# A change to a kernel

A Trainium2 kernel in raw Bass. Each change is traced through the code before it is run; then its result is given, and at the end why.

## The inputs

From the reference program:

~~~python
D_MODEL = 1024
BATCH = 1
SEQ = 1024
DEPTH = 1
DEC_BATCH = 1
DEC_SEQ = 512
PAST_LEN = 128
PLE_DIM = 256
ATTN_WIDTH = D_MODEL // 2
LRU_WIDTH = D_MODEL - ATTN_WIDTH
N_HEADS = 8
HEAD_V = ATTN_WIDTH // N_HEADS
HEAD_QK = HEAD_V // 2
ATTN_SCALE = HEAD_QK ** -0.5
Q_BLOCK = 128
N_BUCKETS = 32
MAX_DIST = 128
LRU_BLOCKS = 8
LRU_BW = LRU_WIDTH // LRU_BLOCKS
LRU_C = 8.0
CONV_W = 4
CONV_LEFT = 2
IN_COLS = 4 * ATTN_WIDTH + 2 * LRU_WIDTH
EPS = 1e-6
kernel_name = "hybrid_diffattn_rglru_encoder"
_drawn_inputs = setup_inputs
def setup_inputs(seed: int = 0) -> dict:
    key = jax.random.key(seed)
    ks = jax.random.split(key, 32)
    f32 = jnp.float32
    nrm = lambda k, s, sc: jax.random.normal(k, s, f32) * sc
    a0 = jax.random.uniform(ks[20], (DEPTH, 2, LRU_WIDTH), f32, 0.9, 0.999)
    s0 = a0 ** (1.0 / LRU_C)
    lru_lambda = jnp.log(s0) - jnp.log1p(-s0)
    return {
        "x_prompt": nrm(ks[0], (BATCH, SEQ, D_MODEL), 1.0),
        "x_sample": nrm(ks[1], (DEC_BATCH, DEC_SEQ, D_MODEL), 1.0),
        "p_prompt": nrm(ks[2], (DEPTH, BATCH, SEQ, PLE_DIM), 1.0),
        "p_sample": nrm(ks[3], (DEPTH, DEC_BATCH, DEC_SEQ, PLE_DIM), 1.0),
        "g_norm": 1.0 + nrm(ks[4], (DEPTH, D_MODEL), 0.02),
        "w_in": nrm(ks[5], (DEPTH, D_MODEL, IN_COLS), D_MODEL ** -0.5),
        "q_norm": 1.0 + nrm(ks[6], (DEPTH, HEAD_QK), 0.02),
        "k_norm": 1.0 + nrm(ks[7], (DEPTH, HEAD_QK), 0.02),
        "lam_q1": nrm(ks[8], (DEPTH, HEAD_QK), 0.1),
        "lam_k1": nrm(ks[9], (DEPTH, HEAD_QK), 0.1),
        "lam_q2": nrm(ks[10], (DEPTH, HEAD_QK), 0.1),
        "lam_k2": nrm(ks[11], (DEPTH, HEAD_QK), 0.1),
        "sub_norm": 1.0 + nrm(ks[12], (DEPTH, HEAD_V), 0.02),
        "rel_bias": nrm(ks[13], (N_BUCKETS, N_HEADS), 0.5),
        "conv_w": nrm(ks[14], (DEPTH, CONV_W, LRU_WIDTH), CONV_W ** -0.5),
        "conv_b": nrm(ks[15], (DEPTH, LRU_WIDTH), 0.01),
        "w_a": nrm(ks[16], (DEPTH, 2, LRU_BLOCKS, LRU_BW, LRU_BW), LRU_BW ** -0.5),
        "b_a": nrm(ks[17], (DEPTH, 2, LRU_WIDTH), 0.1),
        "w_x": nrm(ks[18], (DEPTH, 2, LRU_BLOCKS, LRU_BW, LRU_BW), LRU_BW ** -0.5),
        "b_x": nrm(ks[19], (DEPTH, 2, LRU_WIDTH), 0.1),
        "lru_lambda": lru_lambda,
        "w_out": nrm(ks[21], (DEPTH, ATTN_WIDTH + LRU_WIDTH, D_MODEL), (ATTN_WIDTH + LRU_WIDTH) ** -0.5),
        "w_ple": nrm(ks[22], (DEPTH, PLE_DIM, D_MODEL), PLE_DIM ** -0.5),
        "w_pg": nrm(ks[23], (DEPTH, D_MODEL, D_MODEL), D_MODEL ** -0.5),
        "g_ple": 1.0 + nrm(ks[24], (DEPTH, D_MODEL), 0.02),
    }
def setup_inputs(seed=0):
    import zlib
    import numpy as np
    out = dict(_drawn_inputs(seed))
    spreads = {}
    factors = {'g_norm': 4.446,
     'q_norm': 8.0,
     'k_norm': 8.0,
     'lam_q1': 5.955,
     'lam_k1': 8.0,
     'lam_q2': 2.747,
     'lam_k2': 4.581,
     'sub_norm': 31.708,
     'b_a': 7.87,
     'b_x': 6.099,
     'g_ple': 34.016,
     'conv_b': 5.393}
    for name, (base, spread) in spreads.items():
        noise = np.random.default_rng([zlib.crc32(name.encode()), seed]).standard_normal(out[name].shape)
        drawn = base * np.exp(spread * noise) if base else spread * noise
        out[name] = __import__('jax').numpy.asarray(drawn.astype(out[name].dtype))
    for name, factor in factors.items():
        out[name] = (out[name] * factor).astype(out[name].dtype)
    return out
~~~

## The kernel

This version passes the check below. Parts that the changes do not touch are left out, as marked.

~~~python
from contextlib import ExitStack
import numpy as np
import concourse.bass as bass
from concourse import mybir
F32 = mybir.dt.float32
F32R = mybir.dt.float32r
ALU = mybir.AluOpType
ACT = mybir.ActivationFunctionType
AX = mybir.AxisListType
ds = bass.ds
P = 128
D = 1024
KC = D // P
LONG, SHORT = 1024, 512
T = LONG + SHORT
NT = T // P
NB = T // 512
HEADS, HV, HQ = 8, 64, 32
A = HEADS * HV
W = D - A
LC = W // P
PLE = 256
PC = PLE // P
# ... lines 24 to 45 left out
def encoder_layer(nc, x, x_t, p_in, g_norm, w_in, w_cols, norms, lams, rel_bias, onehot, chan, w_a, w_x,
                  w_out, w_ple, w_pg, g_ple, out):
    ctx = ExitStack()
    def sem(name):
        return ctx.enter_context(nc.semaphore(name))
    def dram(name, shape, dt):
        return nc.dram_tensor(name, shape, dt, kind="Internal").ap()
    z_ch = dram("z_ch", [13 * P, T], F32)
# ... lines 54 to 56 left out
    hpart = dram("hpart", [T, D], F32)
    h_tok = dram("h_tok", [T, D], F32)
    o_tok = dram("o_tok", [T, A], F32)
    line_d = dram("line_d", [HEADS, LINE], F32)
    with ctx:
        def sb(name, shape, dt=F32, at=ctx):
            return at.enter_context(nc.sbuf_tensor(name, shape, dt))
        def psum(name, shape, dt=F32, at=ctx):
            return at.enter_context(nc.psum_tensor(name, shape, dt))
        ident = sb("ident", [P, P])
        neghalf = sb("neghalf", [P, 16])
# ... lines 68 to 75 left out
        sums = sb("sums", [P, 5, 2])
        alias = ExitStack()
# ... lines 78 to 83 left out
        alias = ExitStack()
# ... lines 85 to 89 left out
        alias = ExitStack()
# ... lines 91 to 93 left out
        alias = ExitStack()
# ... lines 95 to 103 left out
        alias = ExitStack()
# ... lines 105 to 107 left out
        alias = ExitStack()
# ... lines 109 to 112 left out
        row = sb("row", [P, T], F32, phase1)
# ... lines 114 to 128 left out
        alias = ExitStack()
# ... lines 130 to 144 left out
        alias = ExitStack()
# ... lines 146 to 159 left out
        wa_lo = sb("wa_lo", [P, LC, D], F32R)
# ... lines 161 to 165 left out
        mse = sb("mse", [P, 8])
# ... lines 167 to 184 left out
        alias = ExitStack()
# ... lines 186 to 189 left out
        wl_hi = sb("wl_hi", [P, LC, D], F32R, phase2)
        alias = ExitStack()
# ... lines 192 to 202 left out
        def put(name, offset, shape, dt=F32):
            return nc.alloc_sbuf_tensor_at(name, shape, dt, offset=offset)
        KB = 1024
        WEIGHTS_A, MIX_IN, E_REGION, V_REGION, O_REGION, RAW, LRU_W = 2496, 37600, 50144, 115680, 132064, 163808, 196576
        wg_hi = put("wg_hi", E_REGION, [P, KC, D], F32R)
        h_sb = put("h_sb", E_REGION + 32 * KB, [P, 4, D])
        t1_raw = put("t1_raw", E_REGION + 48 * KB, [P, LC, 512])
        t1_lo = put("t1_lo", E_REGION + 48 * KB, [P, LC, 512], F32R)
# ... lines 211 to 230 stand in the diff
        m_lo = [put(f"m_lo{s}", O_REGION + (26 + 2 * s) * KB, [P, LC, P], F32R) for s in range(2)]
        sg = [put(f"sg{r}", WEIGHTS_A + 4 * KB * r, [P, D]) for r in range(2)]
        e_sb = put("e_sb", WEIGHTS_A + 8 * KB, [P, 2, D])
        e_junk = put("e_junk", WEIGHTS_A + 28 * KB, [P, D])
        gpB = put("gpB", MIX_IN, [P, D])
        p_sb = put("p_sb", MIX_IN + 4 * KB, [P, 2, PC, P])
        p_hi = put("p_hi", MIX_IN + 6 * KB, [P, 2, PC, P], F32R)
        p_lo = put("p_lo", MIX_IN + 8 * KB, [P, 2, PC, P], F32R)
# ... lines 239 to 253 left out
        TOP, BOTTOM, LEFT, RIGHT = slice(0, LC), slice(LC, KC), slice(0, H1), slice(H1, D)
# ... lines 255 to 259 left out
        pp2 = ExitStack()
        s_ps = psum("s_ps", [P, 2, LONG], F32, pp2)
        w_ps = psum("w_ps", [P, LONG // P, P], F32, pp2)
# ... lines 263 to 268 stand in the diff
        alias = ExitStack()
        hq_ps = psum("hq_ps", [P, 2, 512], F32, alias)
        alias.close()
# ... lines 272 to 278 left out
        x_in = [sem(f"x_in{s}") for s in range(4)]
# ... lines 280 to 307 left out
        o_st = [sem(f"o_st{s}") for s in range(2)]
        mf_in = [sem(f"mf_in{s}") for s in range(2)]
        f_mm = sem("f_mm"); hp_done = sem("hp_done"); hp_out = [sem(f"hp_out{s}") for s in range(2)]
        wo_in = [sem(f"wo_in{s}") for s in range(3)]
# ... lines 312 to 330 stand in the diff
                return 832
            long_now = STEPS[n][2] == 1
            long_next = STEPS[min(n + 2, NSTEP - 1)][2] == 1
# ... lines 334 to 353 left out
        def halves_out(n):
# ... lines 355 to 366 stand in the diff
        def e_bank(r):
            return e_ps if r else h_ps
# ... lines 369 to 427 left out
        STEPS = [(2 * h + u, h, u, qt) for h, u in BLOCKS for qt in range(UNITS[u][0] // P)]
        FIRST = [STEPS.index((2 * h + u, h, u, 0)) for h, u in BLOCKS]
        NSTEP = len(STEPS)
        @block.sync
        def _(sp):
# ... lines 433 to 602 left out
            def store_o(u, i):
                n_tok, first = UNITS[u]
                sp.wait_ge(o_done, 4 * i + 3 + u)
                sp.dma_start(o_tok[first:first + n_tok, ds(P * i, P)].rearrange("(t p) c -> p t c", p=P),
                             O_at[i % 2][:, first // P:(first + n_tok) // P, :]).then_inc(o_st[i % 2], 16)
# ... lines 608 to 619 left out
            def load_mf(t):
                if t >= 2:
                    sp.wait_ge(f_mm, 2 * (t - 1))
                for part in range(2):
                    sp.dma_start(mf[t % 2][:, part, :, :].bitcast(F32),
                                 mix_t[part, :, t * P:(t + 1) * P].rearrange("(k p) t -> p k t", p=P)
                                 ).then_inc(mf_in[t % 2], 16)
            def store_hp(j):
                sp.wait_ge(hp_done, j + 1)
                sp.dma_start(hpart[j // 2 * P:(j // 2 + 1) * P, j % 2 * 512:(j % 2 + 1) * 512], hp[:, j % 2, :]
                             ).then_inc(hp_out[j % 2], 16)
                if j % 2 and j // 2 + 2 < NT:
                    load_mf(j // 2 + 2)
# ... lines 633 to 649 left out
            for n in range(NSTEP - 8):
# ... lines 651 to 673 left out
                if u and qt == 3 and head % 2 and head + 1 < HEADS:
                    store_o(0, head // 2)
# ... lines 676 to 704 stand in the diff
                if g:
                    sp.wait_ge(fin["p_lo"], 2 * g - r)
                sp.dma_start(p_sb[:, r, :, :], p_in[:, t * P:(t + 1) * P].rearrange("(k p) t -> p k t", p=P)
                             ).then_inc(fin[f"p_in{r}"], 16)
# ... lines 709 to 715 stand in the diff
                        sp.wait_ge(fin["y_half"], 2 * r + b + 1)
                        sp.dma_start(out[t * P:(t + 1) * P, c], e_sb[:, r, c]).then_inc(fin[f"y_out{r}"], 16)
            sp.wait_ge(o_mm, 36)
            sp.wait_ge(o_st[0], 16 * 4)
# ... lines 720 to 722 left out
            load_x_again(0)
            store_hp(IN_STEPS - 3)
            store_o(0, HEADS // 2 - 1)
# ... lines 726 to 771 stand in the diff
                    load_p(g + 1, 0)
                for r in (1, 0) if g < LAST else (0, 1):
# ... lines 774 to 779 left out
        def _(gp):
# ... lines 781 to 892 left out
            def o_scale(n):
                gp.wait_ge(fin["o_red"], n + 1)
                gp.tensor_scalar(mso[:, n % 2, :], sso[:, n % 2, :], 1.0 / HV, EPS, ALU.mult, ALU.add
                                 ).then_inc(fin["o_ms"], 1)
# ... lines 897 to 925 stand in the diff
            def sums_low(g):
# ... lines 927 to 933 left out
            def e_scale(g, r):
                k = 2 * g + 2 - r
                gp.wait_ge(fin["esq"], k)
                gp.tensor_scalar(mse[:, r:r + 1], sse[:, r:r + 1], 1.0 / D, EPS, ALU.mult, ALU.add
                                 ).then_inc(fin["ems"], 1)
                gp.wait_ge(fin["ems"], START["ems"] + k)
                gp.tensor_tensor(rse[:, r:r + 1], mse[:, r:r + 1], neghalf[:, 0:1], ALU.pow).then_inc(fin["ers"], 1)
            def add_h(g, r):
                gp.wait_ge(fin["t_done"], 2 * g + 2 - r)
                gp.tensor_tensor(e_sb[:, r, :], e_sb[:, r, :], h_sb[:, slot_of(g, r), :], ALU.add
                                 ).then_inc(fin["y_done"], 1)
            p_low(0, 1)
            p_low(0, 0)
            sums_low(0)
            sum_low(0, 4, s4_raw, s4)
            for g in range(LAST):
# ... lines 950 to 962 left out
                gp.tensor_tensor(rse[:, r:r + 1], mse[:, r:r + 1], neghalf[:, 0:1], ALU.pow).then_inc(fin["ers"], 1)
        @block.scalar
        def _(act):
# ... lines 966 to 1180 left out
            def half_out(j):
                act.wait_ge(f_mm, j + 1)
                if j >= 2:
                    act.wait_ge(hp_out[j % 2], 16 * (j // 2))
                act.activation(hp[:, j % 2, :], half_bank(j), ACT.Copy).then_inc(hp_done, 1)
# ... lines 1186 to 1211 left out
            def mix_high(n):
                act.wait_ge(fin["mixed"], n + 1)
                if n == 1:
                    act.wait_ge(o_tr, 2 * HEADS)
                if n >= 2:
                    act.wait_ge(fin["h_mm"], n - 1)
                act.activation(m_hi[n % 2][:], mr[:], ACT.Copy).then_inc(fin["m_hi"], 1)
# ... lines 1219 to 1225 left out
            def scale_o(n):
                act.wait_ge(fin["o_rs"], n + 1)
                act.wait_ge(fin["o_tr"], n)
                for h in range(HEADS):
# ... lines 1230 to 1268 stand in the diff
                    act.wait_ge(fin["o_norm"], NT)
                else:
                    act.wait_ge(fin["s_lo"], 4 * g)
                act.activation(a21_raw[:], t_ps[:, 0, :, :], ACT.Copy).then_inc(fin["t_act"], 1)
# ... lines 1273 to 1279 left out
            def a22_high(g):
                act.wait_ge(fin["s_sum"], START["s_sum"] + 4 * g + 3)
                if g:
                    act.wait_ge(fin["g_mm"], START["g_mm"] + step_of("p4", g - 1))
                else:
                    act.wait_ge(fin["h_done"], NT)
                act.activation(a22[0][:], t_ps[:, 0, :, :], ACT.Copy).then_inc(fin["t_act"], 1)
# ... lines 1287 to 1293 stand in the diff
                if g:
                    act.wait_ge(fin["g_mm"], START["g_mm"] + step_of(product_before, g - 1))
                else:
                    act.wait_ge(fin["h_mm"], NT)
                    act.wait_ge(fin["h_done"], NT - 1)
                act.activation(pair[0][:], raw[:], ACT.Copy).then_inc(fin["s_hi"], 1)
            def p_high(g, r):
                act.wait_ge(fin[f"p_in{r}"], START[f"p_in{r}"] + 16 * g + 16)
                if g:
                    act.wait_ge(fin["e_mm"], 2 * g - r)
                act.activation(p_hi[:, r, :, :], p_sb[:, r, :, :], ACT.Copy).then_inc(fin["p_hi"], 1)
# ... lines 1305 to 1328 stand in the diff
            sum_high(0, 2, s1_raw, s1, "p5")
            sum_high(0, 3, s2_raw, s2, "p6")
            a22_high(0)
            a12_high(0)
            sum_high(0, 4, s4_raw, s4, "p3")
# ... lines 1334 to 1340 stand in the diff
                act.activation(at, at, ACT.Sigmoid).then_inc(fin["sig"], 1)
            def left_sigmoid(g):
# ... lines 1343 to 1353 stand in the diff
            for g in range(PAIRS):
                if g:
                    gate_sigmoid(g - 1, 3, sg[0][:, LEFT])
# ... lines 1357 to 1385 left out
        def _(dve):
# ... lines 1387 to 1685 left out
            def o_gate(n):
                dve.wait_ge(fin["o_tr"], n + 1)
                dve.wait_ge(fin["g_in"], 16 * n + 16)
                if n:
                    dve.wait_ge(fin["m_lo"], n)
                dve.scalar_tensor_tensor(out=mr[:].rearrange("p a b -> p (a b)"),
                                         in0=t_ps[:, n % 2, :, :].rearrange("p a b -> p (a b)"),
                                         scalar=gains[:, 2:3], in1=Gt[:].rearrange("p a b -> p (a b)"),
                                         op0=ALU.mult, op1=ALU.mult).then_inc(fin["mixed"], 1)
            def mix_low(n):
                dve.wait_ge(fin["m_hi"], n + 1)
                dve.tensor_tensor(m_lo[n % 2][:], mr[:], m_hi[n % 2][:].bitcast(F32), ALU.subtract
# ... lines 1698 to 1742 stand in the diff
            o_normalise(1)
            heads_scaled(2 * HEADS - 1)
            mean_square(2)
            for n in range(NT):
                if n + 1 < NT:
                    o_gate(n + 1)
                if n:
                    add_x(n - 1)
                if n + 1 < NT:
# ... lines 1752 to 1759 stand in the diff
                if g:
                    dve.wait_ge(fin["s_lo"], 4 * g)
                minus(s3_raw[:], t_ps[:, 1, :, :], a21_raw[:], fin["s_sum"])
# ... lines 1763 to 1767 left out
                dve.tensor_tensor(s1_raw[:], t_ps[:, 0, :, :], a21_raw[:], ALU.add).then_inc(fin["s_sum"], 1)
# ... lines 1769 to 1783 left out
                dve.tensor_tensor(at, ps, at, ALU.add).then_inc(fin["c_add"], 1)
# ... lines 1785 to 1828 left out
                dve.tensor_tensor(e_sb[:, r, c], e_sb[:, r, c], gpB[:, c], ALU.mult).then_inc(fin["t_done"], 1)
# ... lines 1830 to 1851 left out
            half_gain(4, 1, LEFT)
            dve.wait_ge(fin["t_done"], 2 * LAST + 4)
            last_sum(1)
# ... lines 1855 to 1866 stand in the diff
            def spread_row(b):
                pe.wait_ge(x_rs, 3 * b + 2)
                for j in range(4):
                    mm = pe.transpose(uT_ps[:, b, j * P:(j + 1) * P],
# ... lines 1871 to 2025 left out
            def values(n, part=None):
# ... lines 2027 to 2037 left out
                for k in ks:
                    for j in range(2):
                        mm = pe.matmul(o_ps[HV * j:HV * j + HV, 0, pair * P:(pair + 1) * P],
# ... lines 2041 to 2044 left out
            def heads_back(blk):
                pe.wait_ge(oT_done, blk + 1)
                for pair in range(UNITS[blk % 2][0] // P // 2):
                    mm = pe.transpose(o_ps[:, 0, pair * P:(pair + 1) * P], oT_sb[:, pair * P:(pair + 1) * P],
                                      ident[:])
                mm.then_inc(o_tr, 1)
            def half_product(f):
                j, k = f // 4, f % 4
                t, c = j // 2, slice(j % 2 * 512, (j % 2 + 1) * 512)
                if k == 0:
# ... lines 2055 to 2061 stand in the diff
                if f < 4:
                    pe.wait_ge(wl_lo_done, k + 1)
                hi, lo = mf[t % 2][:, 0, k, :], mf[t % 2][:, 1, k, :]
# ... lines 2065 to 2071 stand in the diff
                return [EARLY + n // 2] if n in (0, 2) else []
            pe.wait_ge(qlo_done, 2 * NT)
            for n in range(NSTEP):
# ... lines 2075 to 2095 left out
            def turn_o(n):
                pe.wait_ge(fin["o_norm"], n + 1)
                if n >= 2:
                    pe.wait_ge(fin["mixed"], n - 1)
                for c in range(LC):
# ... lines 2101 to 2116 stand in the diff
            def half_tile(j):
                for f in range(4 * j, 4 * j + 4):
                    half_product(f)
            def second_tile():
                half_tile(IN_STEPS + 1)
                turn_o(1)
# ... lines 2123 to 2129 stand in the diff
                    mm = pe.transpose(t_ps[:, bank, k, :], h_sb[:, slot, first + k * P:first + (k + 1) * P], ident[:])
                mm.then_inc(fin["h_tr"], 1)
# ... lines 2132 to 2149 left out
            def gate_part(dst, pair, high, low, start):
                for k in range(LC):
# ... lines 2152 to 2154 left out
                    mm = pe.matmul(dst, pair[1][:, k, :], high[:, k, :], start=False, stop=k == LC - 1,
                                   skip_group_check=True)
                mm.then_inc(fin["g_mm"], 1)
            def p1(g):
                pe.wait_ge(fin["t_dve"], 3 * g + 1)
                if g:
# ... lines 2161 to 2167 stand in the diff
                if g:
# ... lines 2169 to 2175 stand in the diff
                pe.wait_ge(fin["cp"], START["cp"] + 3 * g + 1)
                if g == 0:
                    pe.wait_ge(fin["w_lo"], 5)
# ... lines 2179 to 2182 left out
            def p3(g):
                pe.wait_ge(fin["s_lo"], 4 * g + 4)
                pe.wait_ge(fin["cp"], START["cp"] + 3 * g + 2)
                gate_part(right_ps[:], s4, wg_hi[:, BOTTOM, RIGHT], wg_lo[:, BOTTOM, RIGHT], False)
            def p4(g):
# ... lines 2188 to 2194 stand in the diff
                pe.wait_ge(fin["c_add"], START["c_add"] + 3 * g + 2)
                gate_part(right_ps[:], a12[g % 2], wg_hi[:, BOTTOM, LEFT], wg_lo[:, BOTTOM, LEFT], True)
            def embedding(g, r):
                if g == 0:
# ... lines 2199 to 2205 stand in the diff
                                                      for k in range(PC)])
                mm.then_inc(fin["e_mm"], 1)
            pe.wait_ge(sb_done, 2 * NSTEP)
            turn_o(0)
            values(NSTEP - 2)
            half_tile(IN_STEPS)
# ... lines 2212 to 2225 stand in the diff
            turn_a12(0)
            for g in range(PAIRS):
# ... lines 2228 to 2288 left out
~~~

## The check

Each version is built for the chip and then run in the instruction-level simulator with its race detector on. The run must end, and the outputs must be finite and agree with the reference within bounds. A version can fail by a data race, a semaphore race, a deadlock, NaN or inf, wrong values, a read of memory that it has not written, or a refusal by the build. The simulator fills memory that was never written with NaN and refuses most reads of bytes that still belong to an earlier tile.

## Change 1, to the kernel above

~~~diff
--- before.py
+++ after.py
@@ -211,20 +211,20 @@
         t1_hi = put("t1_hi", E_REGION + 56 * KB, [P, LC, 512], F32R)
         wg_raw = put("wg_raw", RAW, [P, KC, D])
         wg_lo = put("wg_lo", RAW, [P, KC, D], F32R)
-        t2_hi = put("t2_hi", LRU_W, [P, LC, 512], F32R)
-        t2_raw = put("t2_raw", LRU_W + 8 * KB, [P, LC, 512])
-        t2_lo = put("t2_lo", LRU_W + 8 * KB, [P, LC, 512], F32R)
+        t2_hi = put("t2_hi", V_REGION, [P, LC, 512], F32R)
+        t2_raw = put("t2_raw", V_REGION + 8 * KB, [P, LC, 512])
+        t2_lo = put("t2_lo", V_REGION + 8 * KB, [P, LC, 512], F32R)
         t4_hi = put("t4_hi", LRU_W + 16 * KB, [P, LC, 512], F32R)
         t4_raw = put("t4_raw", LRU_W + 24 * KB, [P, LC, 512])
         t4_lo = put("t4_lo", LRU_W + 24 * KB, [P, LC, 512], F32R)
-        wp_hi = put("wp_hi", V_REGION, [P, PC, D], F32R)
-        wp_raw = put("wp_raw", V_REGION + 8 * KB, [P, PC, D])
-        wp_lo = put("wp_lo", V_REGION + 8 * KB, [P, PC, D], F32R)
+        wp_hi = put("wp_hi", LRU_W, [P, PC, D], F32R)
+        wp_raw = put("wp_raw", LRU_W + 8 * KB, [P, PC, D])
+        wp_lo = put("wp_lo", LRU_W + 8 * KB, [P, PC, D], F32R)
         o_in = [put(f"o_in{s}", O_REGION + 2 * KB * s, [P, A]) for s in range(2)]
         O_sq = put("O_sq", O_REGION + 4 * KB, [P, A])
         O_n = put("O_n", O_REGION + 6 * KB, [P, A])
         hp_sb = put("hp_sb", O_REGION + 8 * KB, [P, 2, D])
-        x_rd = put("x_rd", O_REGION + 16 * KB, [P, D])
+        x_rd = [put("x_rd0", O_REGION + 16 * KB, [P, D]), put("x_rd1", MIX_IN + 8 * KB, [P, D])]
         mr = put("mr", O_REGION + 20 * KB, [P, LC, P])
         Gt = put("Gt", O_REGION + 22 * KB, [P, 4, P])
         m_hi = [put("m_hi0", O_REGION + 24 * KB, [P, LC, P], F32R), put("m_hi1", 35264, [P, LC, P], F32R)]
@@ -263,6 +263,9 @@
         o_ps = psum("o_ps", [P, 2, 512], F32, pp2)
         pp2.close()
         pp3 = ExitStack()
+        alias = ExitStack()
+        all_ps = psum("all_ps", [P, 8, 512], F32, alias)
+        alias.close()
         h_ps = psum("h_ps", [P, 2, 512], F32, pp3)
         t_ps = psum("t_ps", [P, 2, LC, P], F32, pp3)
         right_ps = psum("right_ps", [P, 512], F32, pp3)
@@ -312,19 +315,24 @@
         wo_hi_done = sem("wo_hi_done"); wl_lo_done = sem("wl_lo_done"); wa_lo_done = sem("wa_lo_done")
         wg_in = [sem(f"wg_in{s}") for s in range(2)]
         wp_in = sem("wp_in"); wp_hi_done = sem("wp_hi_done"); wp_lo_done = sem("wp_lo_done")
+        SEQ = [0, 1, 8, 2, 9, 3, 10, 4, 11, 5, 6, 7]
+        WHOLE = [SEQ.index(t) for t in range(8, NT)]
+        HALF = [i for i in range(NT) if i not in WHOLE]
+        IN_DRAM = NT - 4
         fin = {k: sem(f"f_{k}") for k in (
             "o_in0", "o_in1", "o_sq", "o_red", "o_ms", "o_inv", "o_rs", "o_norm", "o_tr",
-            "g_in", "mixed", "m_hi", "m_lo", "hp_in0", "hp_in1", "x_in", "x_sum", "h_mm", "h_done",
-            "h_out0", "h_out1", "w_sum", "w_lo", "p_hi", "p_lo",
+            "g_in", "mixed", "m_hi", "m_lo", "hp_in0", "hp_in1", "x_in0", "x_in1", "x_sum", "h_mm", "h_done",
+            "h_out0", "h_out1", "w_hi", "w_sum", "w_lo", "p_hi", "p_lo",
             "t_act", "t_dve", "s_hi", "s_lo", "sig",
-            "e_mm", "e_done", "esq", "t_done", "y_done", "y_half", "y_out0", "y_out1")}
-        SECOND = {"h_in0": ("hp_in0", 8 * NT),
-                  "h_in1": ("hp_in1", 8 * NT), "ems": ("o_ms", NT), "ers": ("o_rs", NT), "h_tr": ("o_tr", NT),
-                  "g_mm": ("h_mm", NT), "cp": ("m_hi", NT), "c_add": ("h_done", NT), "s_sum": ("mixed", NT)}
+            "e_mm", "esq", "t_done", "y_half", "y_out0", "y_out1")}
+        SECOND = {"h_in0": ("hp_in0", 16 * 4),
+                  "h_in1": ("hp_in1", 16 * 4), "ems": ("o_ms", NT), "ers": ("o_rs", NT), "h_tr": ("o_tr", NT),
+                  "g_mm": ("h_mm", NT), "cp": ("m_hi", NT), "c_add": ("h_done", NT), "s_sum": ("mixed", NT),
+                  "y_done": ("x_sum", len(HALF)), "e_done": ("m_lo", NT)}
         START = {name: value for name, (_, value) in SECOND.items()}
         fin.update({name: fin[first] for name, (first, _) in SECOND.items()})
-        fin.update(w_hi=wp_hi_done, w_lo_gp=wp_lo_done, p_in0=wo_in[1], p_in1=wo_in[2])
-        START.update(w_hi=PC, w_lo_gp=PC, p_in0=16 * LC // 2, p_in1=16 * LC // 2)
+        fin.update(p_in0=wo_in[1], p_in1=wo_in[2])
+        START.update(p_in0=16 * LC // 2, p_in1=16 * LC // 2)
         block = ctx.enter_context(nc.Block())
         def split_at(n):
             if n >= NSTEP - 3:
@@ -355,12 +363,16 @@
             return sum(half_out_at(j) for j in range(n))
         IN_STEPS = 16
         def half_bank(j):
-            return o_ps[:, 1, :] if j < IN_STEPS or j % 2 else right_ps[:]
-        def mix_bank(n):
-            return hq_ps if n % 2 else h_ps
+            return o_ps[:, 1, :] if j < IN_STEPS else mix_bank(SEQ.index(j // 2))[:, j % 2, :]
+        def mix_bank(i):
+            if i < 3:
+                return (h_ps[:], hq_ps[:], all_ps[:, 4:8:3, :])[i]
+            return h_ps[:] if i % 2 else hq_ps[:]
         ORDER = [PAIRS - 2, PAIRS - 1] + list(range(PAIRS - 2))
         LAST = PAIRS - 1
         def tile_of(g, r):
+            return SEQ[2 * ORDER[g] + r]
+        def place_of(g, r):
             return 2 * ORDER[g] + r
         def slot_of(g, r):
             return 2 * (g % 2) + r
@@ -676,29 +688,37 @@
             def load_o(n):
                 if n >= 2:
                     sp.wait_ge(fin["o_norm"], n - 1)
-                sp.dma_start(o_in[n % 2][:], o_tok[n * P:(n + 1) * P, :]).then_inc(fin[f"o_in{n % 2}"], 16)
+                t = SEQ[n]
+                sp.dma_start(o_in[n % 2][:], o_tok[t * P:(t + 1) * P, :]).then_inc(fin[f"o_in{n % 2}"], 16)
             def load_mix(n):
                 if n:
                     sp.wait_ge(fin["mixed"], n)
-                sp.dma_start(Gt[:], z_ch[P:, n * P:(n + 1) * P].rearrange("(c r p) t -> p c r t", r=3, p=P)[:, :, 2, :]
+                t = SEQ[n]
+                sp.dma_start(Gt[:], z_ch[P:, t * P:(t + 1) * P].rearrange("(c r p) t -> p c r t", r=3, p=P)[:, :, 2, :]
                              ).then_inc(fin["g_in"], 16)
-            def load_hp(n):
+            def load_hp(k):
+                t = SEQ[HALF[k]]
+                if k >= 2:
+                    sp.wait_ge(fin["h_done"], HALF[k - 2] + 1)
+                for b in range(2):
+                    sp.wait_ge(hp_out[b], 16 * t + 16)
+                sp.dma_start(hp_sb[:, k % 2, :], hpart[t * P:(t + 1) * P, :]).then_inc(fin[f"hp_in{k % 2}"], 16)
+            def load_x_again(n):
+                t = SEQ[n]
                 if n >= 2:
-                    sp.wait_ge(fin["h_done"], n - 1)
-                for b in range(2):
-                    sp.wait_ge(hp_out[b], 16 * n + 16)
-                sp.dma_start(hp_sb[:, n % 2, :], hpart[n * P:(n + 1) * P, :]).then_inc(fin[f"hp_in{n % 2}"], 16)
-            def load_x_again(n):
-                if n:
-                    sp.wait_ge(fin["x_sum"], n)
-                sp.dma_start(x_rd[:], x[n * P:(n + 1) * P, :]).then_inc(fin["x_in"], 16)
+                    if n - 2 in HALF:
+                        sp.wait_ge(fin["x_sum"], HALF.index(n - 2) + 1)
+                    else:
+                        sp.wait_ge(fin["h_done"], n - 1)
+                sp.dma_start(x_rd[n % 2][:], x[t * P:(t + 1) * P, :]).then_inc(fin[f"x_in{n % 2}"], 16)
             def store_h(n):
+                t = SEQ[n]
                 sp.wait_ge(fin["h_done"], n + 1)
-                sp.dma_start(h_tok[n * P:(n + 1) * P, :], h_sb[:, n % 4, :]).then_inc(fin[f"h_out{n % 2}"], 16)
+                sp.dma_start(h_tok[t * P:(t + 1) * P, :], h_sb[:, n % 4, :]).then_inc(fin[f"h_out{n % 2}"], 16)
             def load_h(g, r):
                 t, slot = tile_of(g, r), slot_of(g, r)
-                sp.wait_ge(fin["y_done"], 2 * (g - 2) + 2 - r)
-                sp.wait_ge(fin[f"h_out{t % 2}"], 16 * 4)
+                sp.wait_ge(fin["y_done"], START["y_done"] + 2 * (g - 2) + 2 - r)
+                sp.wait_ge(fin[f"h_out{place_of(g, r) % 2}"], 16 * 4)
                 sp.dma_start(h_sb[:, slot, :], h_tok[t * P:(t + 1) * P, :]).then_inc(fin[f"h_in{r}"], 16)
             def load_p(g, r):
                 t = tile_of(g, r)
@@ -709,7 +729,7 @@
             def store_y(g, r):
                 t = tile_of(g, r)
                 if g < LAST:
-                    sp.wait_ge(fin["y_done"], 2 * g + 2 - r)
+                    sp.wait_ge(fin["y_done"], START["y_done"] + 2 * g + 2 - r)
                     sp.dma_start(out[t * P:(t + 1) * P, :], e_sb[:, r, :]).then_inc(fin[f"y_out{r}"], 16)
                 else:
                     for b, c in enumerate((RIGHT, LEFT)):
@@ -726,46 +746,41 @@
             sp.wait_ge(o_st[1], 16 * 3)
             load_o(0)
             load_o(1)
+            load_hp(0)
+            load_hp(1)
             sp.wait_ge(s_mm, 2 * NSTEP)
             load_wg(1)
-            load_hp(0)
-            load_hp(1)
             store_hp(IN_STEPS - 2)
+            load_mix(1)
             store_hp(IN_STEPS - 1)
-            load_mix(1)
+            for b in range(2):
+                sp.wait_ge(hp_out[b], 16 * IN_STEPS // 2)
+            load_x_again(1)
+            store_o(1, HEADS // 2 - 1)
+            sp.wait_ge(o_st[1], 16 * 4)
             load_o(2)
-            load_x_again(1)
-            sp.wait_ge(o_mm, NSTEP // 2)
-            sp.wait_ge(sb_done, 2 * NSTEP)
-            for k in range(PC):
-                sp.dma_start(wp_raw[:, k, :], w_ple[k * P:(k + 1) * P, :]).then_inc(wp_in, 16)
-            store_hp(IN_STEPS)
-            store_o(1, HEADS // 2 - 1)
-            store_hp(IN_STEPS + 1)
-            sp.wait_ge(o_st[1], 16 * 4)
-            store_hp(IN_STEPS + 2)
-            store_hp(IN_STEPS + 3)
+            load_mf(10)
             for n in range(NT):
                 if n + 3 < NT:
                     load_o(n + 3)
                 if n + 2 < NT:
                     load_mix(n + 2)
                 if 1 <= n < NT - 1:
-                    load_hp(n + 1)
                     load_x_again(n + 1)
-                if 1 <= n <= NT - 4:
+                    if n + 1 in HALF and HALF.index(n + 1) >= 2:
+                        load_hp(HALF.index(n + 1))
+                if 1 <= n <= IN_DRAM:
                     store_h(n - 1)
-                if n in (1, 2):
-                    store_hp(IN_STEPS + 2 * n + 2)
-                    store_hp(IN_STEPS + 2 * n + 3)
-                if n == 3:
+                if n == 4:
+                    load_mf(11)
+                if n == 8:
                     sp.wait_ge(f_mm, 2 * NT)
-                    for b in range(2):
-                        sp.wait_ge(hp_out[b], 16 * NT)
-                    sp.dma_start(gpB[:], bass.AP(tensor=g_ple.tensor, offset=0, ap=[[0, P], [1, D]])
-                                 ).then_inc(gain_in, 16)
+                    for k in range(PC):
+                        sp.dma_start(wp_raw[:, k, :], w_ple[k * P:(k + 1) * P, :]).then_inc(wp_in, 16)
+                if n == 9:
                     load_p(0, 1)
                     load_p(0, 0)
+            sp.dma_start(gpB[:], bass.AP(tensor=g_ple.tensor, offset=0, ap=[[0, P], [1, D]])).then_inc(gain_in, 16)
             for g in range(PAIRS):
                 if g < LAST:
                     load_p(g + 1, 1)
@@ -897,29 +912,21 @@
                 gp.wait_ge(fin["o_ms"], n + 1)
                 gp.tensor_tensor(rso[:, n % 2, :], mso[:, n % 2, :], neghalf[:, 0:HEADS], ALU.pow
                                  ).then_inc(fin["o_rs"], 1)
-            def add_half(n):
-                gp.wait_ge(fin["x_in"], 16 * n + 16)
-                gp.wait_ge(fin[f"hp_in{n % 2}"], 16 * (n // 2) + 16)
-                gp.tensor_tensor(hp_sb[:, n % 2, :], hp_sb[:, n % 2, :], x_rd[:], ALU.add).then_inc(fin["x_sum"], 1)
+            def add_half(k):
+                n = HALF[k]
+                gp.wait_ge(fin[f"x_in{n % 2}"], 16 * (n // 2) + 16)
+                gp.wait_ge(fin[f"hp_in{k % 2}"], 16 * (k // 2) + 16)
+                gp.tensor_tensor(hp_sb[:, k % 2, :], hp_sb[:, k % 2, :], x_rd[n % 2][:], ALU.add
+                                 ).then_inc(fin["x_sum"], 1)
             o_scale(0)
             add_half(0)
             o_scale(1)
-            add_half(1)
+            for k in range(1, len(HALF)):
+                add_half(k)
             for k in range(PC):
                 gp.wait_ge(wp_hi_done, k + 1)
                 gp.tensor_tensor(wp_lo[:, k, :], wp_raw[:, k, :], wp_hi[:, k, :].bitcast(F32),
                                  ALU.subtract).then_inc(wp_lo_done, 1)
-            for n in range(2, NT):
-                add_half(n)
-                if n == 8:
-                    gp.wait_ge(fin["w_sum"], 4)
-                    gp.wait_ge(fin["w_hi"], START["w_hi"] + 6)
-                    gp.tensor_tensor(wg_lo[:, BOTTOM, LEFT], wg_raw[:, BOTTOM, LEFT],
-                                     wg_hi[:, BOTTOM, LEFT].bitcast(F32), ALU.subtract).then_inc(fin["w_lo_gp"], 1)
-                if n == 10:
-                    gp.wait_ge(fin["w_hi"], START["w_hi"] + 7)
-                    gp.tensor_tensor(t4_lo[:], t4_raw[:], t4_hi[:].bitcast(F32), ALU.subtract
-                                     ).then_inc(fin["w_lo_gp"], 1)
             def sum_low(g, i, raw, pair):
                 gp.wait_ge(fin["s_hi"], 4 * g + i)
                 gp.tensor_tensor(pair[1][:], raw[:], pair[0][:].bitcast(F32), ALU.subtract).then_inc(fin["s_lo"], 1)
@@ -1230,39 +1237,36 @@
                     c = slice(HV * h, HV * h + HV)
                     scaled_o = act.activation(O_n[:, c], o_in[n % 2][:, c], ACT.Copy, scale=rso[:, n % 2, h:h + 1])
                 scaled_o.then_inc(fin["o_norm"], 1)
+            def high(out, raw):
+                act.activation(out, raw, ACT.Copy).then_inc(fin["w_hi"], 1)
             def gate_high(i):
                 if i == 0:
                     act.wait_ge(wg_in[0], 64)
-                    act.activation(wg_hi[:, TOP, LEFT], wg_raw[:, TOP, LEFT], ACT.Copy).then_inc(fin["w_hi"], 1)
+                    high(wg_hi[:, TOP, LEFT], wg_raw[:, TOP, LEFT])
                 if i == 1:
                     act.wait_ge(fin["w_sum"], 1)
                     act.wait_ge(o_st[1], 64)
-                    act.activation(t1_hi[:], t1_raw[:], ACT.Copy).then_inc(fin["w_hi"], 1)
+                    high(t1_hi[:], t1_raw[:])
                 if i == 2:
                     act.wait_ge(wg_in[1], 64)
-                    act.activation(wg_hi[:, BOTTOM, RIGHT], wg_raw[:, BOTTOM, RIGHT], ACT.Copy).then_inc(fin["w_hi"], 1)
+                    high(wg_hi[:, BOTTOM, RIGHT], wg_raw[:, BOTTOM, RIGHT])
                 if i == 3:
                     act.wait_ge(fin["w_sum"], 2)
-                    act.activation(wg_hi[:, TOP, RIGHT], wg_raw[:, TOP, RIGHT], ACT.Copy).then_inc(fin["w_hi"], 1)
+                    high(wg_hi[:, TOP, RIGHT], wg_raw[:, TOP, RIGHT])
                 if i == 4:
                     act.wait_ge(fin["w_sum"], 3)
-                    act.activation(t2_hi[:], t2_raw[:], ACT.Copy).then_inc(fin["w_hi"], 1)
+                    high(t2_hi[:], t2_raw[:])
                 if i == 5:
-                    act.activation(wg_hi[:, BOTTOM, LEFT], wg_raw[:, BOTTOM, LEFT], ACT.Copy).then_inc(fin["w_hi"], 1)
+                    high(wg_hi[:, BOTTOM, LEFT], wg_raw[:, BOTTOM, LEFT])
                 if i == 6:
                     act.wait_ge(fin["w_sum"], 4)
-                    act.activation(t4_hi[:], t4_raw[:], ACT.Copy).then_inc(fin["w_hi"], 1)
+                    high(t4_hi[:], t4_raw[:])
             mix_high(0)
             heads_out(2 * HEADS - 1)
-            half_out(IN_STEPS)
+            mix_high(1)
+            act.activation(mse[:, 0:1], neghalf[:, 0:1], ACT.Sqrt, scale=-2.0)
             square_o(2)
-            half_out(IN_STEPS + 1)
-            mix_high(1)
-            half_out(IN_STEPS + 2)
             root_o(2)
-            for k in range(PC):
-                act.wait_ge(wp_in, 32)
-                act.activation(wp_hi[:, k, :], wp_raw[:, k, :], ACT.Copy).then_inc(wp_hi_done, 1)
             def a21_copy(g):
                 act.wait_ge(fin["h_tr"], START["h_tr"] + 4 * g + 1)
                 if g == 0:
@@ -1287,7 +1291,7 @@
             def a12_high(g):
                 act.wait_ge(fin["s_sum"], START["s_sum"] + 4 * g + 4)
                 if g == 0:
-                    act.wait_ge(fin["x_sum"], NT)
+                    act.wait_ge(fin["x_sum"], len(HALF))
                 act.activation(a12[g % 2][0][:], t_ps[:, 1, :, :], ACT.Copy).then_inc(fin["t_act"], 1)
             def sum_high(g, i, raw, pair, product_before):
                 act.wait_ge(fin["s_sum"], START["s_sum"] + 4 * g + i)
@@ -1305,24 +1309,20 @@
             for n in range(NT):
                 if 1 <= n < NT - 1:
                     mix_high(n + 1)
-                if n == 0:
-                    half_out(IN_STEPS + 3)
-                    gate_high(0)
-                if n in (1, 2):
-                    half_out(IN_STEPS + 2 * n + 2)
                 if n + 2 < NT:
                     scale_o(n + 2)
-                if n in (1, 2):
-                    half_out(IN_STEPS + 2 * n + 3)
                 if n + 3 < NT:
                     square_o(n + 3)
-                if n in (1, 2, 3, 4, 6, 7):
-                    gate_high({1: 1, 2: 2, 3: 3, 4: 4, 6: 5, 7: 6}[n])
+                if n in (0, 1, 2, 3, 4, 6, 8):
+                    gate_high({0: 0, 1: 1, 2: 2, 3: 3, 4: 4, 6: 5, 8: 6}[n])
                 if n + 3 < NT:
                     root_o(n + 3)
-                if n == NT - 3:
-                    p_high(0, 1)
-                    p_high(0, 0)
+                if n == NT - 2:
+                    for k in range(PC):
+                        act.wait_ge(wp_in, 32)
+                        act.activation(wp_hi[:, k, :], wp_raw[:, k, :], ACT.Copy).then_inc(wp_hi_done, 1)
+            p_high(0, 1)
+            p_high(0, 0)
             a21_copy(0)
             a11_high(0)
             sum_high(0, 1, s3_raw, s3, "p7")
@@ -1334,7 +1334,7 @@
             def copy_sum(g, name, ps, at, free):
                 act.wait_ge(fin["g_mm"], START["g_mm"] + step_of(name, g))
                 if g:
-                    act.wait_ge(fin["e_done"], 2 * g - free)
+                    act.wait_ge(fin["e_done"], START["e_done"] + 2 * g - free)
                 act.activation(at, ps, ACT.Copy).then_inc(fin["cp"], 1)
             def gate_sigmoid(g, k, at):
                 act.wait_ge(fin["c_add"], START["c_add"] + 3 * g + k)
@@ -1343,11 +1343,11 @@
                 act.wait_ge(fin["g_mm"], START["g_mm"] + step_of("p4", g))
                 act.activation(sg[1][:, LEFT], left_ps[:], ACT.Sigmoid).then_inc(fin["sig"], 1)
             def square_e(g, r):
-                act.wait_ge(fin["e_done"], 2 * g + 2 - r)
+                act.wait_ge(fin["e_done"], START["e_done"] + 2 * g + 2 - r)
                 act.wait_ge(fin["esq"], 2 * g + 1 - r)
                 act.activation(e_junk[:], e_sb[:, r, :], ACT.Square, accum_out=sse[:, r:r + 1]).then_inc(fin["esq"], 1)
             def square_half(k, r, c):
-                act.wait_ge(fin["e_done"], 2 * LAST + k)
+                act.wait_ge(fin["e_done"], START["e_done"] + 2 * LAST + k)
                 act.wait_ge(fin["esq"], 2 * LAST + k - 1)
                 act.activation(e_junk[:, c], e_sb[:, r, c], ACT.Square, scale=D ** -0.5,
                                accum_out=sse[:, 2 + k:3 + k]).then_inc(fin["esq"], 1)
@@ -1698,45 +1698,56 @@
                                   ).then_inc(fin["m_lo"], 1)
             def add_x(n):
                 dve.wait_ge(fin["h_mm"], n + 1)
-                dve.wait_ge(fin["x_sum"], n + 1)
+                if n in HALF:
+                    k = HALF.index(n)
+                    dve.wait_ge(fin["x_sum"], k + 1)
+                    row = hp_sb[:, k % 2, :]
+                else:
+                    dve.wait_ge(fin[f"x_in{n % 2}"], 16 * (n // 2) + 16)
+                    row = x_rd[n % 2][:]
                 if n >= 4:
                     dve.wait_ge(fin[f"h_out{n % 2}"], 16 * min(n // 2, 4))
-                dve.tensor_tensor(h_sb[:, n % 4, :], mix_bank(n)[:].rearrange("p a b -> p (a b)"), hp_sb[:, n % 2, :],
-                                  ALU.add).then_inc(fin["h_done"], 1)
+                dve.tensor_tensor(h_sb[:, n % 4, :].rearrange("p (a b) -> p a b", a=2), mix_bank(n),
+                                  row.rearrange("p (a b) -> p a b", a=2), ALU.add).then_inc(fin["h_done"], 1)
             def minus(out, one, two, done):
                 dve.tensor_tensor(out, one, two, ALU.subtract).then_inc(done, 1)
-            def gate_weights(i):
+            def gate_sum(i):
                 if i == 0:
                     dve.wait_ge(wg_in[0], 64)
                     dve.wait_ge(o_mm, NSTEP // 2)
                     minus(t1_raw[:], wg_raw[:, TOP, RIGHT], wg_raw[:, TOP, LEFT], fin["w_sum"])
                 if i == 1:
-                    dve.wait_ge(fin["w_hi"], START["w_hi"] + 1)
-                    dve.wait_ge(fin["w_sum"], 1)
-                    minus(wg_lo[:, TOP, LEFT], wg_raw[:, TOP, LEFT], wg_hi[:, TOP, LEFT].bitcast(F32), fin["w_lo"])
-                if i == 2:
                     dve.wait_ge(wg_in[1], 64)
                     minus(wg_raw[:, TOP, RIGHT], wg_raw[:, BOTTOM, RIGHT], wg_raw[:, TOP, RIGHT], fin["w_sum"])
+                if i == 2:
+                    dve.wait_ge(fin["w_sum"], 1)
+                    minus(t2_raw[:], wg_raw[:, BOTTOM, RIGHT], t1_raw[:], fin["w_sum"])
                 if i == 3:
                     dve.wait_ge(f_mm, 2 * NT)
-                    minus(t2_raw[:], wg_raw[:, BOTTOM, RIGHT], t1_raw[:], fin["w_sum"])
-                if i == 4:
-                    dve.wait_ge(fin["w_hi"], START["w_hi"] + 2)
                     dve.wait_ge(fin["w_sum"], 3)
-                    minus(t1_lo[:], t1_raw[:], t1_hi[:].bitcast(F32), fin["w_lo"])
-                if i == 5:
-                    dve.wait_ge(fin["w_hi"], START["w_hi"] + 4)
-                    minus(wg_lo[:, TOP, RIGHT], wg_raw[:, TOP, RIGHT], wg_hi[:, TOP, RIGHT].bitcast(F32), fin["w_lo"])
-                if i == 6:
                     minus(t4_raw[:], wg_raw[:, BOTTOM, LEFT], t2_raw[:], fin["w_sum"])
-                if i == 7:
-                    dve.wait_ge(fin["w_hi"], START["w_hi"] + 3)
-                    minus(wg_lo[:, BOTTOM, RIGHT], wg_raw[:, BOTTOM, RIGHT], wg_hi[:, BOTTOM, RIGHT].bitcast(F32),
-                          fin["w_lo"])
-                if i == 8:
-                    dve.wait_ge(fin["w_hi"], START["w_hi"] + 5)
-                    dve.wait_ge(fin["w_sum"], 4)
-                    minus(t2_lo[:], t2_raw[:], t2_hi[:].bitcast(F32), fin["w_lo"])
+            def gate_low(high, out, raw, ahead, sums):
+                dve.wait_ge(fin["w_hi"], ahead)
+                dve.wait_ge(fin["w_sum"], sums)
+                minus(out, raw, high.bitcast(F32), fin["w_lo"])
+            def gate_weights(n):
+                if n < 3:
+                    gate_sum(n)
+                if n == 3:
+                    gate_low(wg_hi[:, TOP, LEFT], wg_lo[:, TOP, LEFT], wg_raw[:, TOP, LEFT], 1, 1)
+                if n == 4:
+                    gate_low(t1_hi[:], t1_lo[:], t1_raw[:], 2, 3)
+                if n == 5:
+                    gate_low(wg_hi[:, TOP, RIGHT], wg_lo[:, TOP, RIGHT], wg_raw[:, TOP, RIGHT], 4, 2)
+                if n == 6:
+                    gate_low(wg_hi[:, BOTTOM, RIGHT], wg_lo[:, BOTTOM, RIGHT], wg_raw[:, BOTTOM, RIGHT], 3, 3)
+                if n == 8:
+                    gate_sum(3)
+                    gate_low(t2_hi[:], t2_lo[:], t2_raw[:], 5, 4)
+                if n == 9:
+                    gate_low(wg_hi[:, BOTTOM, LEFT], wg_lo[:, BOTTOM, LEFT], wg_raw[:, BOTTOM, LEFT], 6, 4)
+                if n == 10:
+                    gate_low(t4_hi[:], t4_lo[:], t4_raw[:], 7, 4)
             o_normalise(0)
             o_gate(0)
             mix_low(0)
@@ -1752,8 +1763,7 @@
                     mix_low(n + 1)
                 if n + 3 < NT:
                     mean_square(n + 3)
-                if n < 9:
-                    gate_weights(n)
+                gate_weights(n)
             def sum_three(g):
                 dve.wait_ge(fin["t_act"], 4 * g + 1)
                 dve.wait_ge(fin["h_tr"], START["h_tr"] + 4 * g + 2)
@@ -1855,12 +1865,12 @@
         @block.tensor
         def _(pe):
             pe.wait_ge(ident_done, 3)
-            def product(dst, pairs, before=None):
+            def product(dst, pairs, before=None, start=True):
                 n = len(pairs)
                 for k, (sh, sl, mh, ml) in enumerate(pairs):
                     if before:
                         before(k)
-                    pe.matmul(dst, sh, mh, start=k == 0, stop=False)
+                    pe.matmul(dst, sh, mh, start=start and k == 0, stop=False)
                     pe.matmul(dst, sh, ml, start=False, stop=False)
                     mm = pe.matmul(dst, sl, mh, start=False, stop=k == n - 1)
                 return mm
@@ -2055,7 +2065,7 @@
                     if j < IN_STEPS:
                         pe.wait_ge(hp_done, j)
                     else:
-                        pe.wait_ge(hp_done, j - 1)
+                        pe.wait_ge(hp_done, IN_STEPS)
                         pe.wait_ge(wt_done, NSTEP)
                     if j % 2 == 0:
                         pe.wait_ge(mf_in[t % 2], 32 * (t // 2) + 32)
@@ -2065,7 +2075,7 @@
                 dst = half_bank(j)
                 pe.matmul(dst, hi, wl_hi[:, k, c], start=k == 0, stop=False)
                 pe.matmul(dst, hi, wl_lo[:, k, c], start=False, stop=False)
-                mm = pe.matmul(dst, lo, wl_hi[:, k, c], start=False, stop=k == 3)
+                mm = pe.matmul(dst, lo, wl_hi[:, k, c], start=False, stop=k == 3 and j < IN_STEPS)
                 if k == 3:
                     mm.then_inc(f_mm, 1)
             def first_due(n):
@@ -2101,16 +2111,19 @@
                     mm = pe.transpose(t_ps[:, n % 2, c, :], O_n[:, c * P:(c + 1) * P], ident[:])
                 mm.then_inc(fin["o_tr"], 1)
             def mix_product(n, between=None):
-                pe.wait_ge(fin["m_lo"], n + 1)
                 if n == 1:
                     pe.wait_ge(wt_done, NSTEP)
                     pe.wait_ge(o_done, 2 * HEADS)
-                if n >= 2:
-                    pe.wait_ge(fin["h_done"], n - 1)
+                if n >= 3:
+                    pe.wait_ge(fin["h_done"], n - 2 if n < 5 else n - 1)
+                if n in WHOLE[1:]:
+                    half_tile(2 * SEQ[n])
+                    half_tile(2 * SEQ[n] + 1)
+                pe.wait_ge(fin["m_lo"], n + 1)
                 for b in range(2):
                     c = slice(b * 512, (b + 1) * 512)
                     mm = product(mix_bank(n)[:, b, :], [(m_hi[n % 2][:, k, :], m_lo[n % 2][:, k, :], wa_hi[:, k, c],
-                                                         wa_lo[:, k, c]) for k in range(LC)])
+                                                         wa_lo[:, k, c]) for k in range(LC)], start=n in HALF)
                     if between and b == 0:
                         between()
                 mm.then_inc(fin["h_mm"], 1)
@@ -2123,7 +2136,7 @@
             def turn_h(g, r, cols, bank):
                 slot, first = slot_of(g, r), cols.start
                 if g < 2:
-                    pe.wait_ge(fin["h_done"], tile_of(g, r) + 1)
+                    pe.wait_ge(fin["h_done"], place_of(g, r) + 1)
                 else:
                     pe.wait_ge(fin[f"h_in{r}"], START[f"h_in{r}"] + 16 * (g - 1))
                 for k in range(LC):
@@ -2161,7 +2174,7 @@
                     pe.wait_ge(fin["sig"], 4 * g - 1)
                 else:
                     pe.wait_ge(fin["w_lo"], 1)
-                    pe.wait_ge(fin["h_done"], NT)
+                    pe.wait_ge(fin["h_done"], NT - 1)
                 gate_part(left_ps[:], a11, wg_hi[:, TOP, LEFT], wg_lo[:, TOP, LEFT], True)
             def p5(g):
                 pe.wait_ge(fin["s_lo"], 4 * g + 2)
@@ -2169,7 +2182,6 @@
                     pe.wait_ge(fin["c_add"], START["c_add"] + 3 * g)
                 else:
                     pe.wait_ge(fin["w_lo"], 2)
-                    pe.wait_ge(hp_done, 2 * NT)
                 gate_part(right_ps[:], s1, t1_hi, t1_lo, True)
             def p6(g):
                 pe.wait_ge(fin["s_lo"], 4 * g + 3)
@@ -2188,7 +2200,7 @@
                 pe.wait_ge(fin["t_dve"], 3 * g + 2)
                 pe.wait_ge(fin["c_add"], START["c_add"] + 3 * g + 1)
                 if g == 0:
-                    pe.wait_ge(fin["w_lo_gp"], START["w_lo_gp"] + 2)
+                    pe.wait_ge(fin["w_lo"], 7)
                 gate_part(left_ps[:], a22, t4_hi, t4_lo, False)
             def p2(g):
                 pe.wait_ge(fin["t_dve"], 3 * g + 3)
@@ -2199,7 +2211,9 @@
                     pe.wait_ge(wp_lo_done, PC)
                 pe.wait_ge(fin["p_lo"], 2 * g + 2 - r)
                 if g:
-                    pe.wait_ge(fin["e_done"], 2 * g - r)
+                    pe.wait_ge(fin["e_done"], START["e_done"] + 2 * g - r)
+                elif r == 0:
+                    pe.wait_ge(fin["h_done"], NT)
                 for b in range(2):
                     c = slice(b * 512, (b + 1) * 512)
                     mm = product(e_bank(r)[:, b, :], [(p_hi[:, r, k, :], p_lo[:, r, k, :], wp_hi[:, k, c], wp_lo[:, k, c])
@@ -2212,14 +2226,9 @@
             heads_back(2 * HEADS - 1)
             pe.wait_ge(wa_lo_done, LC)
             mix_product(0, second_tile)
-            half_tile(IN_STEPS + 2)
-            half_tile(IN_STEPS + 3)
             for n in range(1, NT - 1):
                 turn_o(n + 1)
                 mix_product(n)
-                if n in (1, 2):
-                    half_tile(IN_STEPS + 2 * n + 2)
-                    half_tile(IN_STEPS + 2 * n + 3)
             turn_a21(0)
             turn_a11(0)
             mix_product(NT - 1, lambda: turn_a22(0))
~~~

### Trace

1. Inventory, in diff order.
- Layout: t2_* move to V_REGION, wp_* move to LRU_W, and `x_rd` becomes two slots, the second at MIX_IN + 8 KB.
- PSUM: `all_ps` aliases all eight banks.
- Semaphores: SEQ, WHOLE and HALF appear. `x_in` splits in two, `w_hi` gets its own semaphore, y_done rides on x_sum and e_done on m_lo.
- `half_bank` and `mix_bank` are remapped, and late halves stay in PSUM.
- SP: loads are indexed by SEQ, load_hp by HALF. load_mf(10) and load_mf(11) are explicit; wp and gpB load later.
- GpSimd: eight add_half calls, and no wg_lo or t4_lo.
- ScalarE: late half_out calls are removed, mix_high(1) moves, a Sqrt is added, and wp_hi moves to n = 10.
- VectorE: add_x has two sources, and gate_weights is split.
- TensorE: `start=n in HALF`, with half tiles inside mix_product.

2. Index tables. SEQ is [0,1,8,2,9,3,10,4,11,5,6,7]. WHOLE is therefore [2,4,6,8] and HALF is [0,1,3,5,7,9,10,11]. len(HALF) is 8. hp_in0 and hp_in1 each receive four loads, which is 64, equal to `16 * 4`.

3. Does x_rd1 collide? It spans 45792 to 49888, below E_REGION at 50144. It overlaps p_lo, written by GpSimd in `p_low` after its last add_half. What lived there earlier is declared in left-out lines. SP waits on both hp_out semaphores at 128 before load_x_again(1), and eight stores per slot make exactly 128.

4. PSUM banks. By the printed order h_ps takes 0 and 1, t_ps takes 2 and 3, right_ps takes 4, and hq_ps takes 5 and 6. `all_ps[:, 4:8:3, :]` names banks 4 and 7. Mix 2 uses 4 and 7; mix 3 reuses h_ps after add_x(0), and its wait is h_done >= 1. Mix 4 reuses hq_ps after add_x(1), wait 2. Mix 5 follows add_x(3), wait 4. Mix 11 follows add_x(9), wait 10. Each wait equals the required value.

5. Accumulation for the whole tiles. Tile 8's halves start banks 4 and 7 with `start=k == 0`. The product then runs with start False, so it adds where the written bits are set, as the Trainium skill's PSUM page says. No printed matmul starts those banks in between. Tile 9 at n = 4 issues both half tiles just before its product, in the same banks. The sums are sound.

6. mf flow. load_mf(10) waits f_mm >= 18, reached after halves 16 and 17 of tile 8. load_mf(11) at n = 4 waits for 20, reached inside mix 4. f_mm reaches 24 in mix 8, which needs h_done >= 7, from add_x(6) at VectorE's n = 7. wp at LRU_W loads after f_mm 24, and t4_raw is also behind it. t2_raw in V_REGION follows gate_sum(0)'s wait on o_mm.

7. Gate splits. ScalarE counts w_hi: TL 1, t1 2, BR 3, TR 4, t2 5, BL 6, t4 7. The gate_low waits are 1, 2, 4, 3, 5, 6, 7 for TL, t1, TR, BR, t2, BL, t4, all matching. w_lo keeps its order for 1 to 5, and t4 makes 7, which p4 waits for.

8. hp and x loads. load_hp(2) at SP's n = 2 waits h_done 1, and load_hp(7) at n = 10 waits h_done 10. load_x_again(4) follows the whole tile 2 and waits h_done 3. These slots are freed by the right readers. load_hp(0) now issues ahead of `sp.wait_ge(s_mm, 2 * NSTEP)`; the earlier tenant of O_REGION + 8 KB is in left-out lines, so that stays open.

9. ScalarE's moved calls. The old order after heads_out was half_out(16), square_o(2), half_out(17), mix_high(1). The new one is
`mix_high(0)`, `heads_out(2 * HEADS - 1)`, `mix_high(1)`, the Sqrt, `square_o(2)`.
Does anything ahead of mix_high(1) now depend on square_o(2)? mix_high(1) begins with `act.wait_ge(fin["mixed"], n + 1)`, that is mixed >= 2.

10. Who raises mixed to 2? Only o_gate increments it at this stage; the s_sum use starts after NT. VectorE's order is o_normalise(0), o_gate(0), mix_low(0), then unchanged:
`o_normalise(1)`, `heads_scaled(2 * HEADS - 1)`, `mean_square(2)`, then the loop, whose first trip calls `o_gate(1)`.
After o_gate(0) mixed is 1. The second increment lies behind mean_square(2).

11. What does mean_square(2) need? Its body is left out. Its role shows from the calls: square_o(n + 3) on ScalarE pairs with mean_square(n + 3) on VectorE and then root_o(n + 3) on ScalarE, with semaphores "o_sq" and "o_red" between. It reduces the squares in the single O_sq buffer, so a correct ordering must have it wait for square_o(2). ScalarE issues that only after mix_high(1) passes.

12. The cycle is then: ScalarE holds at mixed >= 2 before square_o(2); VectorE holds in mean_square(2) for its squares before o_gate(1). ScalarE and VectorE queues are strict FIFO, as the Trainium skill's PSUM page states, so neither later call can overtake. TensorE waits for m_lo 2 in mix_product(1), and SP for mixed 2 at load_mix(2). In the old code square_o(2) preceded mix_high(1), so the same VectorE order ran through.

13. Can another path break it? The loop's mix_high starts at n = 1 and the only square_o(2) call is the one behind. No other engine increments mixed. The stall occurs on every schedule.

14. Remaining places. y_done adds START 8 in load_h and store_y, and e_done adds START NT in its printed waits. p1 waits h_done 11, which covers add_x(10) reading hq_ps. embedding r = 0 waits for NT before using h_ps. No second fault shows in printed lines.

15. Weighing. The open items, O_REGION's earlier tenant and x_rd1's, rest on unseen lines. The crossing of mix_high(1) and mean_square(2) is independent of timing. The forecast is a hang early in the mixing stage, with the reservation that mean_square's own wait is unseen.

Verdict before the run: it deadlocks (chance of passing: 10 in 100).

### Result

The version deadlocked.

~~~text
DeadlockException: Deadlock detected!
simulate(): machine quiescent with 7 timeline(s) still parked — deadlock:
  Core 0: ACT waits for DVE, DVE waits for ACT.
  Core 0: ACT is stuck at I-3072 (EventSemaphore, just before kernel.py:1225): f_mixed (Sem228) is 1 and must be >= 2. DVE I-5419 (TensorScalarPtr, kernel.py:1691) would add 1, but comes 5 instructions after I-5410, where DVE is stuck; 34 more instructions would add to it.
  Core 0: DVE is stuck at I-5410 (TensorReduce, kernel.py:1678): f_o_sq (Sem220) is 2 and must be >= 3. ACT I-3077 (Activation, kernel.py:1229) would add 1, but comes 5 instructions after I-3072, where ACT is stuck; 9 more instructions would add to it.
  Core 0: PE is stuck at I-10623 (EventSemaphore, just before kernel.py:2111): f_o_norm (Sem225) is 2 and must be >= 3. ACT I-3089 (Activation, kernel.py:1238) would add 1, but comes 15 instructions after I-3072, where ACT is stuck; 9 more instructions would add to it.
  Core 0: SP is stuck at I-725 (DMACopy, kernel.py:697): f_mixed (Sem228) is 1 and must be >= 2. DVE I-5419 (TensorScalarPtr, kernel.py:1691) would add 1, but comes 5 instructions after I-5410, where DVE is stuck; 34 more instructions would add to it.
  Core 0: PL is stuck at I-1546 (EventSemaphore, just before kernel.py:919): f_x_in1 (Sem234) is 16 and must be >= 32. SP I-739 (DMACopy, kernel.py:713) would add 16, but comes 7 instructions after I-725, where SP is stuck; 4 more instructions would add to it.
~~~

## Trying a fix

Steps 9 to 12 found it: ACT parks in `mix_high(1)` at `f_mixed` 1 of 2, DVE in `mean_square(2)` at `f_o_sq` 2 of 3. With VectorE's order kept, ScalarE must issue `square_o(2)` before `mix_high(1)`.

~~~diff
--- before.py
+++ after.py
@@ -1264,7 +1264,7 @@
             mix_high(0)
             heads_out(2 * HEADS - 1)
+            square_o(2)
             mix_high(1)
             act.activation(mse[:, 0:1], neghalf[:, 0:1], ACT.Sqrt, scale=-2.0)
-            square_o(2)
             root_o(2)
             def a21_copy(g):
~~~

With `square_o(2)` first, `f_o_sq` reaches 3, `mean_square(2)` passes, and `o_gate(1)` raises `f_mixed` to 2 for ScalarE and `load_mix(2)`. `load_o(2)` precedes SP's stop, so its data arrives. No count changes. In the loop each `square_o` already precedes the next `mix_high`. The risk is what the hang hid: `load_hp(0)` issued earlier, the open sums of the whole tiles, and regions declared in unseen lines. Chance of passing: 80 in 100.

The patched version failed with a data race.

~~~text
RaceCondition: Single-core race (core 0)
WRITE(p_lo_85) without proper synchronization with prior op READ(x_rd1_71) which is Pool instruction #327, but this WRITE is only synchronized with Pool instructions through #325.
Prior Instruction I-1562 :  PL TensorTensor wait:S[f_hp_in1]>=64 out=[dt.float32@hp_sb_69_set+1024:[[2048, 128], [1, 1024]]] in=[dt.float32@hp_sb_69_set+1024:[[2048, 128], [1, 1024]], dt.float32@x_rd1_71_set:[[1024, 128], [1, 1024]]] op=AluOpType.add  update:S[f_x_sum]++1
Current Instruction I-1568 :  PL TensorTensor wait:S[f_p_hi]>=1 out=[dt.float32r@p_lo_85_set+256:[[512, 128], [1, 256]]] in=[dt.float32@p_sb_83_set+256:[[512, 128], [1, 256]], dt.float32@p_hi_84_set+256:[[512, 128], [1, 256]]] op=AluOpType.subtract  update:S[f_p_lo]++1
~~~

### A second try, on top of the first

The first fault is gone: the deadlock has cleared, and a race that it hid now shows. `x_rd1` spans `MIX_IN` + 8 to 12 KB, and `p_lo` spans + 8 to 10 KB. The named read takes `f_hp_in1` at 64, so it is `add_half(7)`: `HALF[7]` is 11, slot 1. The write on `f_p_hi` at 1 is `p_low(0, 1)`. The message counts Pool as synchronized only through #325; the read is #327. The change's `x_rd` line put the row there, and no wait on the last add came with it. `add_half(7)` raises `f_x_sum` to `len(HALF)`, so a Pool wait for that before `p_low(0, 1)` orders the two. There one wait covers both printed `p_low` calls and the `sums_low(0)` behind them, with the layout kept.

~~~diff
--- before.py
+++ after.py
@@ -950,4 +950,5 @@
                 gp.tensor_tensor(e_sb[:, r, :], e_sb[:, r, :], h_sb[:, slot_of(g, r), :], ALU.add
                                  ).then_inc(fin["y_done"], 1)
+            gp.wait_ge(fin["x_sum"], len(HALF))
             p_low(0, 1)
             p_low(0, 0)
~~~

The wait for 8 counts exactly the eight `add_half` increments, all issued earlier by Pool, so it cannot hang. The `y_done` increments on the same semaphore come from `add_h`, behind this wait in Pool's order, so none of them races it. No count or address changes. What remains is the pair phase, not yet known to be clean: `e_done` counted from `START`, the reused banks, and unseen lines. Chance of passing: 80 in 100.

The patched version passed the check.

The pass confirms that both faults are gone in the simulator; the patched version was not run on a chip. The swap cures the deadlock and puts `square_o(2)` back ahead of `mix_high(1)`, giving up that one reordering. Pool now waits for its last `add_half` before `p_low(0, 1)`. The second run showed the swap sufficient for the deadlock. No further place to mend shows in the printed lines.

## Why change 1 failed

A queue cannot overtake its own waiting instruction: the Trainium skill's PSUM page calls the ScalarE and VectorE queues strict FIFO. Before the change `square_o(2)` stood ahead of `mix_high(1)`. A chip would hang too (not run), since the semaphore counts do not depend on timing.

For the race, the check does not take Pool's queue order as completion: it asks for a wait, direct or through other engines, or an explicit drain, that covers the last read. Before, the single `x_rd` lay clear of `p_lo`. Both named instructions run on all 128 partitions, and each Pool core finishes its own 16 partitions of one instruction before it starts the next, so a chip may not meet this race (inferred, not run).

The trace in hindsight. Steps 9 to 12 decided the deadlock. Step 12 is false in "TensorE waits for m_lo 2 in mix_product(1)": `turn_o(2)` comes first, and PE is stuck with f_o_norm 2 where 3 is needed. Step 11 rested on the unprinted body of `mean_square`; the message settles it, f_o_sq 2 against 3.

Step 3 saw that `p_lo` overlaps x_rd1 but named only GpSimd program order between them; the second run reports a race there. So step 14 is false in "No second fault shows in printed lines". Steps 3 and 8 left earlier tenants of the memory open; the patched version ran through with that layout and no race was reported on it.

To carry over. When a call that waits is moved ahead of another call on the same in-order queue, find the instruction that raises the awaited semaphore and check that neither it nor anything before it on its own queue waits, directly or through another queue, for the call just overtaken. When a buffer is moved, also check that a wait, direct or through other engines, or an explicit drain orders its last reader before the next writer of those bytes; this check asked for that even between two Pool instructions.
